# A change to a kernel

A Trainium2 kernel in raw Bass. Each change is traced through the code before it is run; then its result is given, and at the end why.

## The inputs

From the reference program:

~~~python
D_MODEL = 1024
BATCH = 1
SEQ = 256
DEPTH = 1
EPS = 1e-6
CONV_WIDTH = D_MODEL
CONV_K = 3
GDN_HEADS = 8
GDN_DK = 128
GDN_DV = 128
GDN_CONV_K = 4
GDN_CHUNK = 64
GDN_QK = GDN_HEADS * GDN_DK
GDN_VW = GDN_HEADS * GDN_DV
D_FF = 256 * ((8 * D_MODEL // 3 + 255) // 256)
FFN_CONV_K = 3
IN_SPLITS = (CONV_WIDTH, CONV_WIDTH, CONV_WIDTH, GDN_QK, GDN_QK, GDN_VW, GDN_VW, GDN_HEADS, GDN_HEADS, D_MODEL, D_MODEL)
IN_WIDTH = sum(IN_SPLITS)
N_HEADS_A = 8
HEAD_DIM_A = 64
ROPE_DIM_A = HEAD_DIM_A // 4
NOPE_DIM_A = HEAD_DIM_A - ROPE_DIM_A
KV_RANK = 128
IDX_HEADS = 8
IDX_DIM = 32
IDX_ROPE_DIM = IDX_DIM // 4
TOPK_MAX = 256
N_HEADS_B = 8
HEAD_DIM_B = 64
WIDTH_A = N_HEADS_A * HEAD_DIM_A
WIDTH_B = N_HEADS_B * HEAD_DIM_B
MIX_WIDTH = WIDTH_A + WIDTH_B
Q_BLOCK = 128
ROPE_THETA = 500000.0
PEER_HEADS = 8
N_KEYS = 128
N_EXPERTS = N_KEYS * N_KEYS
PEER_KEY_DIM = 128
PEER_TOPK = 16
PEER_CHUNK = 128
IN_COLS = sum(IN_SIZES)
_drawn_inputs = setup_inputs
def setup_inputs(seed=0):
    out = dict(first_inputs(seed))
    for name, value in second_inputs(seed + 1).items():
        if name != "x":
            out[name + "_2"] = value
    return out
def setup_inputs(seed=0):
    import zlib
    import numpy as np
    out = dict(_drawn_inputs(seed))
    spreads = {}
    factors = {'gdn_norm_g': 5.913,
     'norm_ffn_g': 3.335,
     'g_mix_2': 2.732,
     'g_kv_2': 7.882,
     'g_out_a_2': 8.0,
     'g_out_b_2': 8.0,
     'g_ffn_2': 5.813}
    for name, (base, spread) in spreads.items():
        noise = np.random.default_rng([zlib.crc32(name.encode()), seed]).standard_normal(out[name].shape)
        drawn = base * np.exp(spread * noise) if base else spread * noise
        out[name] = jnp.asarray(drawn.astype(out[name].dtype))
    for name, factor in factors.items():
        out[name] = (out[name] * factor).astype(out[name].dtype)
    return out
~~~

## The kernel

This version passes the check below. Parts that the changes do not touch are left out, as marked.

~~~python
from contextlib import ExitStack
import numpy as np
import concourse.bass as bass
from concourse import mybir
F32 = mybir.dt.float32
U32 = mybir.dt.uint32
I32 = mybir.dt.int32
ALU = mybir.AluOpType
ACT = mybir.ActivationFunctionType
AX = mybir.AxisListType
P = 128
S = 256
NT = S // P
D = 1024
KT = D // P
# ... lines 16 to 19 left out
TAKE, PK = 64, 16
THETA = 500000.0
TWO_PI = (6.28125, 0.0019350051879882812, 3.019915981956753e-07)
SLOTS, DIAGS, LAG = 6, 8, 2
FF = 2816
FT = FF // P
BANK = 512
# ... lines 27 to 42 left out
def constant_table():
# ... lines 44 to 54 left out
    key = np.arange(S)[None, :]
# ... lines 56 to 83 left out
NS = 3
UPS = FT // 2
INPUTS = """x norm_mix_g w_in conv_a_w gdn_conv_w gdn_A_log gdn_dt_bias gdn_norm_g w_a_out w_b_out w_o norm_ffn_g
w_up ffn_conv_w w_down norm_final_g c_2 positions_2 w_ada_2 b_ada_2 g_mix_2 w_in_2 g_kv_2 w_uk_2 w_uv_2 b_forget_2
g_out_a_2 g_out_b_2 w_out_2 g_ffn_2 w_peer_q_2 peer_keys1_2 peer_keys2_2 g_final_2""".split()
# ... lines 89 to 94 left out
score_used fb_dve fb_act cum_done lg_done exp_done pv_ready orow_done oss_done piece_used
wout_ready x3_done best_done soft_done eid_done gelu_done dot_done
# ... lines 97 to 102 left out
        self.n += 1
    def wait(self):
        self.eng.wait_ge(self.sem, self.n)
# ... lines 106 to 120 stand in the diff
    table, wide, at = {}, 4, PAIR0
    for name in names:
        if name == "|":
            wide = 2
            continue
        b = at % 4 if wide == 4 else len(table) % 2
        table[name] = (at, b, turns[b])
        turns[b] += 1
        at += 1
    return table
PAIR = pair_table()
NORM0 = 44
MOD0 = 48 + 2 * (UPS - 1)
# ... lines 134 to 140 stand in the diff
        for j in range(JOIN.get(g, 0)):
            free.insert(j, known)
            known += 1
        i = free.pop(0)
        free.append(i)
        turn, before = held.get(i, (0, None))
        table.append((i, turn, before))
        held[i] = (turn + 1, g)
    return table
GATHER = slot_table()
def weight_blocks(A):
    w_in = A["w_in"][0].rearrange("(k p) n -> p k n", p=P)
    at = {"bg": 0, "cg": 1024, "xv": 2048, "q": 3072, "k": 4096, "v": 5120, "z": 6144, "ga": 7184, "gb": 8208}
# ... lines 154 to 158 left out
    def inp(name, half):
        c = at[name] + half * BANK
# ... lines 161 to 163 left out
    add("ab", w_in[:, :, 7168:7184], KT, 16, "ab_ready", 1)
    inp("z", 0), inp("z", 1)
    for half in range(2):
# ... lines 167 to 171 left out
        for half in range(2):
# ... lines 173 to 176 left out
    for m in range(UPS):
# ... lines 178 to 180 left out
        if m % 2 == 0 and m >= 2:
            add("down", down[:, 2 * m - 4:2 * m, :], 4, D, "down_ready", 2)
    add("down", down[:, FT - 2:FT, :], 2, D, "down_ready", 0)
# ... lines 184 to 212 stand in the diff
    with ctx:
        def sb(name, shape, dt=F32):
            return ctx.enter_context(nc.sbuf_tensor(name, shape, dt))
# ... lines 216 to 219 left out
        x = sb("x", [P, NT, D])
        xc = sb("xc", [P, D + NT * D])
        hT = sb("hT", [P, KT, S])
# ... lines 223 to 236 left out
        xn = xc[:, D:].rearrange("p (t d) -> p t d", t=NT)
        ident = cst[:, C_ID:C_ID + P]
        ones = cst[:, C_ONE:C_ONE + P]
        def region(kb, n):
            return arena[:, kb * 256:kb * 256 + n]
        def tiles(kb):
# ... lines 243 to 267 left out
        nfg = region(90, D)
        ada = [region(34 + 16 * i, 4096).rearrange("p (k n) -> p k n", k=KT) for i in range(2)]
        acc = region(66, 6 * D)
        csil = sb("csil", [P, KT])
        modc = sb("modc", [P, 2, KT])
        modb = region(34, 4 * D).rearrange("p (m n) -> p m n", m=4)
        ka = region(0, 4 * S).rearrange("p (f s) -> p f s", f=4)
        kb = region(4, 4 * S).rearrange("p (f s) -> p f s", f=4)
        va = region(8, NT * BANK).rearrange("p (t n) -> p t n", t=NT)
        vb = region(12, NT * BANK).rearrange("p (t n) -> p t n", t=NT)
        ikT = region(16, S)
# ... lines 279 to 285 stand in the diff
        ikrep = region(27, 2 * P)[:, P:2 * P]
        rtmp = region(28, 4 * 72).rearrange("p (m n) -> p m n", m=4)
# ... lines 288 to 303 left out
        gffn, gfin, keys = region(82, D), region(82, D), region(86, P)
# ... lines 305 to 321 left out
        spare = region(28, D)
# ... lines 323 to 326 left out
        g_in = [sem(f"g_in{i}") for i in range(SLOTS + sum(JOIN.values()))]
# ... lines 328 to 330 left out
        landed = [16 * sum(2 if b[0] in ("up", "ab") else 1 for b in blocks[i % NS:i + 1:NS]) for i in range(len(blocks))]
        def slot(i):
            k, n = blocks[i][2:4]
            return wr[i % NS][:, 0:k * n].rearrange("p (k n) -> p k n", k=k)
        ab = wr[6 % NS][:, 0:KT * (32 + H)].rearrange("p (k n) -> p k n", k=KT)
        pieces = [A[f"piece{j}"] for j in range(len(PIECE_FROM))]
        wpq0 = next(i for i, b in enumerate(blocks) if b[0] == "wpq")
        gring = [wr[(wpq0 + i // 2 - 1) % NS][:, (i % 2) * 2 * D:(i % 2 + 1) * 2 * D] for i in range(SLOTS)]
        gring += [xc[:, 0:2 * D]] + [region(kb0, 2 * D) for kb0 in (8, 19, 70, 50, 58)]
        def piece_at(j):
            n = PIECE_FROM[j][2]
# ... lines 342 to 347 stand in the diff
            return bank[PAIR[name][1]]
        def emptied(eng, name):
            _, b, turn = PAIR[name]
            eng.wait_ge(bank_free[b], turn + 1)
        def empties(name):
            return bank_free[PAIR[name][1]]
# ... lines 354 to 358 left out
        def _(sp):
# ... lines 360 to 375 left out
            for i, (name, src, k, cols, _, _) in enumerate(blocks):
# ... lines 377 to 383 left out
                if name == "ab":
                    for g in range(2):
                        sp.dma_start(ab[:, :, 32 * g:32 * g + H], src[:, :, g * H:(g + 1) * H]).then_inc(w_in[i % NS], 16)
# ... lines 387 to 390 left out
                else:
                    sp.dma_start(slot(i), src).then_inc(w_in[i % NS], 16)
# ... lines 393 to 408 left out
                if name == "tok":
# ... lines 410 to 412 left out
                    sp.dma_start(fbw[:, :, :], A["w_in_2"][0].rearrange("(k p) n -> p k n", p=P)[:, :, 2488:2496]).then_inc(s["small_in"], 16)
                    sp.wait_ge(s["pair_ready"], MOD0 + 9)
                    sp.dma_start(gffn, A["g_ffn_2"][0].partition_broadcast(P)).then_inc(s["ffg_in"], 16)
                    for n, key in enumerate(("peer_keys1_2", "peer_keys2_2")):
                        sp.dma_start(keys[:, n * 64:(n + 1) * 64], A[key][0]).then_inc(s["ffg_in"], 16)
# ... lines 418 to 437 left out
        def _(pe):
            pairs = [0]
            def weights(i):
                pe.wait_ge(w_in[i % NS], landed[i])
# ... lines 442 to 478 left out
            def wide_by_tile(i, act, first):
                for t in range(NT):
                    if t:
                        turn_tile(1)
                    for b in range(2):
                        pe.wait_ge(bank_free[(first + 2 * t + b) % 4], first // 4 + 1)
# ... lines 485 to 662 left out
            for m in range(UPS):
# ... lines 664 to 670 left out
                for step in downs:
# ... lines 672 to 674 left out
                    for t in range(NT):
                        for r in range(2):
                            f = 2 * step + r
                            for n in range(2):
                                row = 2 * (step % 2) + r
                                mm = nc.tensor.matmul(bank[4 + 2 * n + t][:, :], act_ffn[:, f, t * P:(t + 1) * P],
                                                      slot(i)[:, row, n * BANK:(n + 1) * BANK],
# ... lines 682 to 691 left out
            assert blocks[i][0] == "tok" and pairs[0] == PAIR0
            at = {"tok": i, "qb": i + 1, "kb": i + 2, "qa": i + 3, "vb": i + 4, "wout": i + 5, "wpq": i + 7}
            assert i + 9 == len(blocks)
            tiles_of = [slice(t * P, (t + 1) * P) for t in range(NT)]
            def claim_bank(name):
                place, b, turn = PAIR[name]
                assert place == pairs[0], name
                pairs[0] += 1
                pe.wait_ge(bank_free[b], turn)
                return bank[b]
            def landed_piece(j):
                pe.wait_ge(p_in[j % 2], 16 * (j // 2 + 1))
                return piece_at(j)
            def turn(name, t, k0, rows_done):
                pe.wait_ge(s["xn_done"], rows_done)
                o = claim_bank(name)
# ... lines 708 to 738 stand in the diff
                                              start=k == 0, stop=k == KT - 1)
                mm.then_inc(s["pair_ready"], 1)
            def forget(t):
                o = claim_bank(f"fb{t}")
                pe.wait_ge(s["small_in"], 48)
                for k in range(KT):
                    mm = nc.tensor.matmul(o[0:H, 0:P], fbw[:, k, :], hT[:, k, tiles_of[t]], start=k == 0, stop=k == KT - 1)
                mm.then_inc(s["pair_ready"], 1)
            def index_rows(t):
                pe.wait_ge(s["lat_done"], t + 1)
                o = claim_bank(f"idx{t}")
                for j, src in enumerate((tokp[:, 144:272], tokp[:, 272:400], ikrep, latn)):
                    mm = nc.tensor.transpose(o[:, j * P:(j + 1) * P], src, ident)
                mm.then_inc(s["pair_ready"], 1)
            def index_scores(t, j):
                emptied(pe, f"idx{t}")
                o = claim_bank(f"sc{t}{'abcd'[j]}")
# ... lines 756 to 760 left out
            def queries_a(t):
                pe.wait_ge(s["rope_done"], 3 * t + 3)
                o = claim_bank(f"qr{t}")
                for f in range(4):
                    mm = nc.tensor.transpose(o[:, f * P:(f + 1) * P], qtok[:, f * P:(f + 1) * P], ident)
                mm.then_inc(s["pair_ready"], 1)
            def keys_a(t):
                emptied(pe, f"idx{t}")
                o = claim_bank(f"kn{t}")
# ... lines 770 to 774 left out
            def values_a(t):
                o = claim_bank(f"va{t}")
                nc.tensor.matmul(o[:, :], latT, wuv, start=True, stop=True).then_inc(s["pair_ready"], 1)
            def logits(t, unit):
                n = (t + 1) * P
                br, pr = unit < 4, unit % 4
                if unit == 0:
                    emptied(pe, f"kb{t}b")
                    pe.wait_ge(s["cum_done"], t + 1)
                if unit == 4:
# ... lines 785 to 795 stand in the diff
                                              start=False, stop=True, skip_group_check=True)
                mm.then_inc(s["pair_ready"], 1)
            def turned(t, unit):
                pe.wait_ge(s["exp_done"], 2 * (UNITS * t + unit + 1))
                o = claim_bank(f"pT{t}{unit}")
# ... lines 801 to 804 left out
                        mm = nc.tensor.transpose(o[:, j * P:(j + 1) * P], lgs[t][:, unit % ring, f, b * P:(b + 1) * P], ident)
                mm.then_inc(s["pair_ready"], 1)
# ... lines 807 to 813 stand in the diff
                        for b in (2, 3):
                            pe.wait_ge(bank_free[b], max(v[2] for v in PAIR.values() if v[1] == b) + 1)
                if unit == 4:
                    emptied(pe, f"va{t}")
                emptied(pe, f"pT{t}{unit}")
                src = vb if br else va
                for f, h in enumerate(att_heads(pr)):
                    for b in range(t + 1):
                        j = f * (t + 1) + b
                        mm = nc.tensor.matmul(bank[(4, 2)[t] + br][:, h * 64:(h + 1) * 64], pTs[t][:, unit % (4, 2)[t], j * P:(j + 1) * P],
                                              src[:, b, h * 64:(h + 1) * 64], start=b == 0, stop=b == t)
                mm.then_inc(s["pv_ready"], 1)
            def peer_queries(t, j):
                o = claim_bank(f"pq{t}{j}")
                if t == 0:
                    weights(at["wpq"] + j // 2)
                    w = slot(at["wpq"] + j // 2)[:, :, (j % 2) * 2 * P:(j % 2 + 1) * 2 * P]
                else:
                    w = landed_piece(PIECE["wpq"] + j)
                for f in range(2):
                    for k in range(KT):
                        mm = nc.tensor.matmul(o[:, f * P:(f + 1) * P], w[:, k, f * P:(f + 1) * P], hT[:, k, tiles_of[t]],
                                              start=k == 0, stop=k == KT - 1)
                mm.then_inc(s["pair_ready"], 1)
            def key_scores(t, j):
                emptied(pe, f"pq{t}{j}")
                for half in range(2):
                    o = claim_bank(f"ks{t}{j}{'ab'[half]}")
# ... lines 842 to 846 left out
            def until(tick):
                while summed[0] < min(tick - LAG, SETS):
                    n = summed[0]
                    summed[0] += 1
                    t, c = divmod(n, P)
                    slot_of, filling, _ = GATHER[n]
                    if n == P:
                        emptied(pe, "ks13a")
                        emptied(pe, "ks13b")
                    pe.wait_ge(g_in[slot_of], 16 * (filling + 1))
                    pe.wait_ge(s["diag_done"], n + 1)
                    for half in range(2):
                        mm = nc.tensor.matmul(bank[(6, 0)[t] + half][:, :], diag[:, n % DIAGS, :],
                                              gring[slot_of][:, D + half * BANK:D + (half + 1) * BANK], start=c == 0, stop=c == P - 1)
                        if n == SETS - 1 and half == 0:
                            mm.then_inc(s["half_done"], 1)
                    mm.then_inc(s["pe_used"], 1)
            for t in range(NT):
                for step in range(UPS - 3, UPS):
                    if t == 0 and step != UPS - 2:
                        weights(downs_at + (step == UPS - 1))
                    if t == 1 and step == UPS - 1:
                        turn("h0a", 0, 0, 5)
                        turn("h0b", 0, 4, 5)
                    pe.wait_ge(s["act_done"], step + 1)
                    for r in range(2):
                        f = 2 * step + r
                        row = 2 * (step % 2) + r
                        for n in range(2):
                            mm = nc.tensor.matmul(bank[4 + 2 * n + t][:, :], act_ffn[:, f, t * P:(t + 1) * P],
                                                  slot(downs_at + (step == UPS - 1))[:, row, n * BANK:(n + 1) * BANK],
                                                  start=False, stop=f == FT - 1)
# ... lines 879 to 927 stand in the diff
                weights(at["wout"] + n)
                for k in range(4, KT):
                    nc.tensor.matmul(bank[6 + n][:, :], hT[:, k, tiles_of[0]], slot(at["wout"] + n)[:, k, :], start=k == 4, stop=False)
            turn("ma0", 0, 0, 8)
            emptied(pe, "ma0")
            for n in range(2):
# ... lines 934 to 942 stand in the diff
            emptied(pe, "g0b")
            for h, name in enumerate(("pqz", "pq00")):
                o = claim_bank(name)
                weights(at["wpq"])
                for k in range(KT):
                    mm = nc.tensor.matmul(o[:, 0:P], slot(at["wpq"])[:, k, h * P:(h + 1) * P], hT[:, k, tiles_of[0]],
                                          start=k == 0, stop=k == KT - 1)
                mm.then_inc(s["pair_ready"], 1)
            emptied(pe, "key")
            for h, (query, name) in enumerate((("pqz", "ksz"), ("pq00", "ks00"))):
                emptied(pe, query)
                for half in range(2):
                    o = claim_bank(name + "ab"[half])
                    r = slice(64 * half, 64 * half + 64)
                    nc.tensor.matmul(o[:, 0:P], qpT[r, h, :], keysT[r, :], start=True, stop=True).then_inc(s["pair_ready"], 1)
            forget(1)
            for j in range(1, 4):
                peer_queries(0, j)
# ... lines 961 to 985 stand in the diff
                    logits(1, step)
                if step == 1:
# ... lines 988 to 991 left out
                    mixed(1, step - 2)
            until(T_TURN)
# ... lines 994 to 1000 stand in the diff
                w = landed_piece(PIECE["wout"] + q)
                for k in range(KT):
                    mm = nc.tensor.matmul(bank[2 + q // 2][:, (q % 2) * 256:(q % 2 + 1) * 256], hT[:, k, tiles_of[1]], w[:, k, :],
                                          start=k == 0, stop=k == KT - 1)
                mm.then_inc(s["wout_ready" if q % 2 else "piece_used"], 1)
            until(T_QUERY - 2)
# ... lines 1007 to 1018 stand in the diff
        @block.scalar
        def _(act):
            chain = Chain(act, s["act_chain"])
            A_ = nc.scalar.activation
            def first_stats():
                A_(stat[:, 4:5], eps[:, 0:1], ACT.Sqrt)
                for t in range(NT):
# ... lines 1026 to 1028 left out
                    A_(stat[:, 4 + t:5 + t], stat[:, t:t + 1], ACT.Sqrt, scale=1.0 / D, bias=eps[:, 0:1]).then_inc(s["rt_done" if t else "rt0_done"], 1)
            def tile_stats(t, ready, each=2):
# ... lines 1031 to 1033 left out
                A_(stat[:, 4 + t:5 + t], stat[:, t:t + 1], ACT.Sqrt, scale=1.0 / D, bias=eps[:, 0:1]).then_inc(s["rt_done"], 1)
            def norm_evac(n, scale, bias=None):
                for b in range(2):
                    act.wait_ge(s["tr_done"], 4 * n + b + 1)
                    for f in range(2):
                        k = 2 * b + f
                        src = bank[4 + b][:, f * S:(f + 1) * S]
                        if bias is None:
                            A_(hT[:, k, :], src, ACT.Copy, scale=scale(k)).then_inc(s["hTa"], 1)
                        else:
                            A_(hT[:, k, :], src, ACT.Identity, scale=scale(k), bias=bias(k)).then_inc(s["hTa"], 1)
# ... lines 1045 to 1137 left out
            def turn_evac(name, t, scale, bias=None):
                act.wait_ge(s["pair_ready"], filled(name))
                for k in range(4):
                    src = bank_of(name)[:, k * P:(k + 1) * P]
                    dst = hT[:, (4 if name == f"mb{t}" else 0) + k, t * P:(t + 1) * P]
                    if bias is None:
                        ins = A_(dst, src, ACT.Copy, scale=scale(k))
                    else:
                        ins = A_(dst, src, ACT.Identity, scale=scale(k), bias=bias(k))
                    if k == 3:
                        ins.then_inc(empties(name), 1)
            def copy_bank(name, dst, cols, scale=1.0, func=ACT.Copy, first=0, free=True):
                act.wait_ge(s["pair_ready"], filled(name))
                src = bank_of(name)[:, first:first + cols]
                if len(dst.shape) == 3:
                    src = src.rearrange("p (a c) -> p a c", a=dst.shape[1])
                elif len(dst.shape) == 4:
                    src = src.rearrange("p (a b c) -> p a b c", a=dst.shape[1], b=dst.shape[2])
                ins = A_(dst, src, func, scale=scale)
                if free:
                    ins.then_inc(empties(name), 1)
            def mod_scale(k):
                return modc[:, 1, k:k + 1]
            def mod_shift(k):
                return modc[:, 0, k:k + 1]
            def latent_stats(t):
                emptied(act, f"tok{t}")
                chain(A_(rls[0][:, 0, 0, :], tokp[:, 0:P], ACT.Square, accum_out=stat[:, 8 + t:9 + t]))
                chain.wait()
                A_(stat[:, 10 + t:11 + t], stat[:, 8 + t:9 + t], ACT.Sqrt, scale=1.0 / P, bias=eps[:, 0:1]).then_inc(s["lat_rt"], 1)
# ... lines 1168 to 1172 left out
                A_(small[:, 3, c], small[:, 2, c], ACT.Ln, bias=1.0).then_inc(s["fb_act"], 1)
            def copy_index(t):
                copy_bank(f"idx{t}", iqT, 2 * P, free=False)
# ... lines 1176 to 1182 stand in the diff
                br, pr = int(unit < 4), unit % 4
                emptied(act, f"lg{t}{unit}")
                for f, h in enumerate(att_heads(pr)):
                    part = lgs[t][:, unit % (4, 2)[t], f, :]
                    c = (2 * br + t) * H + h
                    m = 2 * (UNITS * t + unit) + f
                    A_(part, part, ACT.Exp, scale=-1.0, bias=amax[:, m:m + 1], accum_out=ssum[:, c:c + 1]).then_inc(s["exp_done"], 1)
# ... lines 1190 to 1195 left out
            def branch_stats(t, br):
                c = 2 * t + 1 - br
                act.wait_ge(s["orow_done"], c + 1)
                chain(A_(rls[0].rearrange("p r u s -> p (r u s)")[:, 0:BANK], xn[:, t, br * BANK:(br + 1) * BANK], ACT.Square,
                         accum_out=stat[:, 16 + c:17 + c]))
                chain.wait()
                A_(stat[:, 20 + c:21 + c], stat[:, 16 + c:17 + c], ACT.Sqrt, scale=1.0 / BANK, bias=eps[:, 0:1]).then_inc(s["oss_done"], 1)
# ... lines 1203 to 1205 left out
            def copy_peer(t, j):
                copy_bank(f"pq{t}{j}", qpT[:, 2 * j:2 * j + 2, :], 2 * P)
            def copy_scores(t, j):
                for half in range(2):
                    copy_bank(f"ks{t}{j}{'ab'[half]}", scr[t][:, half, 2 * j:2 * j + 2, :], 2 * P)
# ... lines 1211 to 1221 left out
            def until(tick):
                while laid[0] < min(tick - 1, SETS):
                    n = laid[0]
                    laid[0] += 1
                    if n % PK == 5 and n // PK + 1 < 2 * H:
                        soften(n // PK + 1)
                    if n == P + 40:
                        tile_stats(0, "x_final")
                    expert_gelu(n)
            tile_stats(0, "x2_done")
            tile_stats(0, "fin_done", 1)
            turn_evac("h0a", 0, mod_scale, mod_shift)
            tile_stats(1, "x2_done")
            tile_stats(1, "fin_done", 1)
            copy_bank("tok0", tokp, 440)
            latent_stats(0)
# ... lines 1238 to 1275 stand in the diff
            copy_bank("pqz", qpT[:, 0, :], P)
            copy_bank("pq00", qpT[:, 1, :], P)
            for h, name in enumerate(("ksz", "ks00")):
                for half in range(2):
                    copy_bank(name + "ab"[half], scr[0][:, half, h, :], P)
# ... lines 1281 to 1283 left out
                if j == 1:
                    soften(0)
# ... lines 1286 to 1314 stand in the diff
                    copy_bank("qr1", qa, BANK)
                if step >= 1:
# ... lines 1317 to 1320 left out
                    branch_stats(1, 1)
            until(att_tick(UNITS + 1) + 3)
# ... lines 1323 to 1337 stand in the diff
            for half in range(2):
                act.wait_ge(s["x_final"], 3 + half)
# ... lines 1340 to 1342 left out
                if half == 0:
                    chain(A_(amax[:, 3:4], amax[:, 1:2], ACT.Identity, scale=1.0 / D, bias=eps[:, 0:1]))
                    chain.wait()
            A_(stat[:, 5:6], amax[:, 2:3], ACT.Sqrt, scale=1.0 / D, bias=amax[:, 3:4]).then_inc(s["rt_done"], 1)
        @block.vector
        def _(dve):
# ... lines 1349 to 1356 left out
            def norm_evac(n, scale, bias=None):
                for b in range(2, 4):
                    dve.wait_ge(s["tr_done"], 4 * n + b + 1)
                    for f in range(2):
                        k = 2 * b + f
                        V.tensor_scalar(hT[:, k, :], bank[4 + b][:, f * S:(f + 1) * S], scale(k),
# ... lines 1363 to 1410 left out
            first, last = slice(0, 12), slice(12, 24)
# ... lines 1412 to 1545 left out
            for n in range(8):
# ... lines 1547 to 1550 left out
                if n < 4:
                    scale, dst = Gtok[:, t, H + h0:H + h0 + 4], Vb[:, 4 * g:4 * g + 4, :]
                elif t == 0:
                    scale, dst = DT[:, h0:h0 + 4, P - 1], Kd[:, h0:h0 + 4, :]
                else:
                    scale, dst = kbs[:, h0:h0 + 4], Kb[:, h0:h0 + 4, :]
                V.tensor_tensor(dst, src, scale.unsqueeze(2).to_broadcast([P, 4, P]), ALU.mult).then_inc(s["tok_done"], 1)
# ... lines 1558 to 1655 left out
            def turn_evac(name, t):
                dve.wait_ge(s["pair_ready"], filled(name))
                for k in range(4, KT):
                    ins = V.tensor_scalar(hT[:, k, t * P:(t + 1) * P], bank_of(name)[:, (k - 4) * P:(k - 3) * P],
                                          modc[:, 1, k:k + 1], modc[:, 0, k:k + 1], ALU.mult, ALU.add)
                    if k == KT - 1:
                        ins.then_inc(empties(name), 1)
# ... lines 1663 to 1675 left out
            def rotate_tok(t):
# ... lines 1677 to 1687 left out
                V.tensor_scalar(latn, tokp[:, 0:P], stat[:, 12 + t:13 + t], None, ALU.mult).then_inc(s["lat_done"], 1)
            def rotate_q(t):
                emptied(dve, f"qa{t}")
                rotate(t, qtok.rearrange("p (h n) -> p h n", h=H), H, ROPE // 2, 0)
# ... lines 1692 to 1708 left out
            def index_sum(t, j):
                n = (t + 1) * P
                emptied(dve, f"sc{t}{'abcd'[j]}")
                part = score[:, 0:n]
                for b in range(2):
                    src = rls[t][:, j % (4, 2)[t], b, :]
                    w = iws[:, t, 4 * b + j:4 * b + j + 1]
                    if j == 0 and b == 0:
                        ins = V.tensor_scalar(part, src, w, None, ALU.mult)
                    else:
                        ins = V.scalar_tensor_tensor(out=part, in0=src, scalar=w, in1=part, op0=ALU.mult, op1=ALU.add)
                    if b:
                        ins.then_inc(s["score_used"], 1)
                        dve.wait_ge(s["score_used"], 4 * t + j + 1)
                    else:
                        chain(ins)
                        chain.wait()
# ... lines 1726 to 1742 left out
            def mask_logits(t, unit):
                ring, n, name = (4, 2)[t], (t + 1) * P, f"lg{t}{unit}"
                dve.wait_ge(s["pair_ready"], filled(name))
                if unit >= ring:
                    dve.wait_ge(s["pair_ready"], filled(f"pT{t}{unit - ring}"))
                for f in range(2):
                    m = 2 * (UNITS * t + unit) + f
                    ins = V.tensor_tensor_reduce(lgs[t][:, unit % ring, f, :], bank_of(name)[:, f * n:(f + 1) * n],
                                                 neg[t] if unit < 4 else negA[:, 0:n], -1.0, -FAR, ALU.add, ALU.min, amax[:, m:m + 1])
                    if f:
                        ins.then_inc(empties(name), 1)
# ... lines 1754 to 1798 left out
            def route(head, step):
                t, h = divmod(head, H)
                cols = slice(h * PK, (h + 1) * PK)
                halves = range(2)
                first, second = slice(0, 8), slice(8, PK)
# ... lines 1804 to 1844 left out
                if step == 9:
                    chain.wait()
                    chain(V.max_index(bpos[:, second], best[:, second], sums))
                    V.tensor_scalar(gsoft[:, t, cols], best[:, 0:PK], best[:, 0:1], None, ALU.subtract).then_inc(s["best_done"], 1)
# ... lines 1849 to 1872 left out
                if step == 16:
                    chain.wait()
                    V.tensor_copy(eid[:, t, cols], pick[:, 0, 0:PK]).then_inc(s["eid_done"], 1)
# ... lines 1876 to 1894 left out
            def until(tick):
                while dotted[0] < min(tick, SETS):
                    n = dotted[0]
                    dotted[0] += 1
                    t, c = divmod(n, P)
                    if n < 5:
                        for step in (range(9), (9, 10), (11, 12), (13, 14), (15, 16))[n]:
                            route(1, step)
                    if n == LAG:
                        for step in range(3):
                            softmax_sum(0, step)
                    if n >= PK + 4 and (n - 4) % PK == 0 and (n - 4) // PK + 1 < 2 * H:
                        route((n - 4) // PK + 1, STEPS - 1)
                    if n >= 4 and 2 <= (n - 4) // PK + 2 < 2 * H:
                        route((n - 4) // PK + 2, (n - 4) % PK)
                    if n % PK in (8, 9, 10) and n // PK + 1 < 2 * H:
                        softmax_sum(n // PK + 1, n % PK - 8)
                    if n == P + 36:
                        gated_add(0, "pe_used", (P, P), 3, "x_final", (6, 7))
                    if n == P + 52:
                        finish(0)
                    if c == 0:
                        dve.wait_ge(s["h2_done"], t + 1)
                    slot_of, filling, _ = GATHER[n]
                    dve.wait_ge(g_in[slot_of], 16 * (filling + 1))
                    V.tensor_tensor_reduce(gring[slot_of][:, 0:D], h2[t], gring[slot_of][:, 0:D], 1.0, 0.0, ALU.mult, ALU.add,
                                           dots[:, t, c:c + 1]).then_inc(s["dot_done"], 1)
            finish_block(0)
            turn_evac("h0b", 0)
# ... lines 1924 to 1928 left out
            forget_logits(0)
            dve.wait_ge(s["ffg_in"], 48)
# ... lines 1931 to 1936 stand in the diff
            mask_scores(0)
            take_round(0)
            mask_logits(0, 0)
            take_round(0)
            mask_logits(0, 1)
            for _ in range(3):
                take_round(0)
            rotate_q(0)
            mask_logits(0, 2)
            for _ in range(3):
                take_round(0)
            mask_taken(0)
            mask_logits(0, 3)
            mask_logits(0, 4)
            mask_logits(0, 5)
            branch_rows(0, 1)
            mask_logits(0, 6)
# ... lines 1954 to 1960 stand in the diff
            peer_rows(0)
            peer_evac(0)
            rotate_tok(1)
# ... lines 1964 to 1985 stand in the diff
                if unit == 4:
                    mask_taken(1)
                mask_logits(1, unit)
# ... lines 1989 to 1998 left out
            branch_rows(1, 0)
            until(att_tick(UNITS + 1) + 5)
# ... lines 2001 to 2009 stand in the diff
            until(SETS)
            dve.wait_ge(s["half_done"], 1)
# ... lines 2012 to 2026 left out
        def _(pool):
# ... lines 2028 to 2068 left out
            for n in range(SETS):
# ... lines 2070 to 2074 left out
                if n == 0:
                    pool.wait_ge(s["wout_ready"], 2)
                elif n == 2:
                    pool.wait_ge(s["pair_ready"], filled("pq01"))
                elif n == 4:
                    pool.wait_ge(s["pair_ready"], filled("pq03"))
# ... lines 2081 to 2116 left out
~~~

## The check

Each version is built for the chip and then run in the instruction-level simulator with its race detector on. The run must end, and the outputs must be finite and agree with the reference within bounds. A version can fail by a data race, a semaphore race, a deadlock, NaN or inf, wrong values, a read of memory that it has not written, or a refusal by the build. The simulator fills memory that was never written with NaN and refuses most reads of bytes that still belong to an earlier tile.

## Change 1, to the kernel above

~~~diff
--- before.py
+++ after.py
@@ -106,15 +106,15 @@
 PAIR0 = 79
 UNITS = 8
 STEPS = 17
-T_TURN, T_WOUT, T_QUERY = 74, 76, 93
+T_TURN, T_WOUT, T_QUERY = 72, 74, 94
 def att_tick(step):
-    return 32 + 4 * step
+    return 20 + 5 * step
 def att_heads(pr):
     return (4 * (pr % 2) + pr // 2, 4 * (pr % 2) + pr // 2 + 2)
 def pair_table():
-    names = ("h0a h0b tok0 fb0 key qb0a idx0 qb0b sc0a sc0b sc0c sc0d kb0a kb0b lg00 lg01 qa0 lg02 pT00 kn0 va0 lg03 pT01 pT02 qr0 pT03 vb0 "
-             "lg04 lg05 pT04 lg06 pT05 lg07 pT06 pT07 h1a h1b mb0 ma0 tok1 g0a g0b pqz pq00 ksza kszb ks00a ks00b fb1 pq01 ks01a ks01b pq02 ks02a ks02b pq03 ks03a ks03b "
-             "idx1 qb1a qb1b sc1a sc1b kb1a kb1b sc1c sc1d qa1 kn1 va1 vb1 | "
+    names = ("h0a h0b tok0 fb0 key qb0a idx0 h1a h1b qb0b sc0a sc0b sc0c sc0d tok1 kb0a kb0b lg00 lg01 qb1a lg02 pT00 qa0 kn0 va0 lg03 pT01 qb1b "
+             "pT02 qr0 pT03 kb1a vb0 lg04 lg05 pT04 kb1b lg06 pT05 qa1 lg07 pT06 pT07 vb1a mb0 ma0 vb1b g0a g0b pqz pq00 ksza kszb ks00a ks00b fb1 "
+             "pq01 ks01a ks01b pq02 ks02a ks02b pq03 ks03a ks03b idx1 sc1a sc1b sc1c sc1d kn1 va1 | "
              "lg10 lg11 qr1 pT10 lg12 pT11 lg13 pT12 lg14 pT13 lg15 pT14 lg16 pT15 lg17 pT16 pT17 mb1 ma1 g1a g1b "
              "pq10 ks10a ks10b pq11 ks11a ks11b pq12 ks12a ks12b pq13 ks13a ks13b").split()
     turns = [len(range(b, PAIR0, 4)) for b in range(4)]
@@ -134,7 +134,7 @@
 def up_pair(m, g):
     return 48 + 2 * m + g + (9 if m == UPS - 1 else 0)
 ADA_AT = {1: [0], 2: [1, 2], 3: [3], 4: [4, 5], 5: [6], 6: [7, 8], 7: [9], 8: [10, 11]}
-JOIN = {SLOTS: 1, 82: 3, 116: 2}
+JOIN = {SLOTS: 1, 78: 3, 120: 2}
 def slot_table():
     free, table, held, known = list(range(SLOTS)), [], {}, SLOTS
     for g in range(SETS):
@@ -184,29 +184,25 @@
     w2 = A["w_in_2"][0].rearrange("(k p) n -> p k n", p=P)
     def until(name, src, n, signal, count):
         out.append((name, src, KT, n, signal, count))
-    until("tok", w2[:, :, 512:952], 440, "pair_ready", PAIR["tok0"][0] + 1)
-    until("qb", w2[:, :, 952:1464], BANK, "pair_ready", PAIR["qb0b"][0] + 1)
-    until("kb", w2[:, :, 1464:1976], BANK, "pair_ready", PAIR["kb0b"][0] + 1)
-    until("qa", w2[:, :, 0:512], BANK, "pair_ready", PAIR["qa0"][0] + 1)
-    until("vb", w2[:, :, 1976:2488], BANK, "pair_ready", PAIR["vb0"][0] + 1)
+    until("tok", w2[:, :, 512:952], 440, "pair_ready", PAIR["tok1"][0] + 1)
+    until("qb", w2[:, :, 952:1464], BANK, "pair_ready", PAIR["qb1b"][0] + 1)
+    until("kb", w2[:, :, 1464:1976], BANK, "pair_ready", PAIR["kb1b"][0] + 1)
+    until("qa", w2[:, :, 0:512], BANK, "pair_ready", PAIR["qa1"][0] + 1)
+    until("vb", w2[:, :, 1976:2488], BANK, "pair_ready", PAIR["vb1b"][0] + 1)
     for name, w in (("wout", "w_out_2"), ("wpq", "w_peer_q_2")):
         for half in range(2):
             src = A[w][0].rearrange("(k p) n -> p k n", p=P)[:, :, half * BANK:(half + 1) * BANK]
             until(name, src, BANK, *(("wout_ready", half + 1) if name == "wout" else ("pair_ready", PAIR[f"pq0{2 * half + 1}"][0] + 1)))
     return out
-PIECE_FROM = [("w_in_2", 512, 220), ("w_in_2", 732, 220)]
-PIECE_FROM += [("w_in_2", c + h, 256) for c in (952, 1464, 0, 1976) for h in (0, 256)]
-PIECE_FROM += [(w, c, 256) for w in ("w_out_2", "w_peer_q_2") for c in range(0, D, 256)]
+PIECE_FROM = [(w, c, 256) for w in ("w_out_2", "w_peer_q_2") for c in range(0, D, 256)]
 def piece_rows(inputs):
     out = []
     for w, c, n in PIECE_FROM:
         block = inputs[w][0][:, c:c + n].reshape(KT, P, n)
         out.append(np.ascontiguousarray(block.transpose(1, 0, 2).reshape(P, KT * n)))
     return out
-PIECE = {"tok": 0, "qb": 2, "kb": 4, "qa": 6, "vb": 8, "wout": 10, "wpq": 14}
-PIECE_DONE = [("piece_used", 1)] + [("pair_ready", PAIR[n][0] + 1) for n in ("tok1", "qb1a", "qb1b", "kb1a", "kb1b")] + [
-    ("piece_used", 2), ("pair_ready", PAIR["qa1"][0] + 1), ("piece_used", 3), ("pair_ready", PAIR["vb1"][0] + 1),
-    ("piece_used", 4), ("wout_ready", 3), ("piece_used", 5), ("wout_ready", 4)] + [
+PIECE = {"wout": 0, "wpq": 4}
+PIECE_DONE = [("piece_used", 1), ("wout_ready", 3), ("piece_used", 2), ("wout_ready", 4)] + [
     ("pair_ready", PAIR[f"pq1{j}"][0] + 1) for j in range(4)]
 def program(nc, A, out):
     ctx = ExitStack()
@@ -279,7 +275,7 @@
         iqT = region(17, 2 * P).rearrange("p (b s) -> p b s", b=2)
         latT, latn = region(18, 2 * P)[:, 0:P], region(18, 2 * P)[:, P:2 * P]
         qa = region(19, 4 * P).rearrange("p (f s) -> p f s", f=4)
-        qb = region(21, 4 * P).rearrange("p (f s) -> p f s", f=4)
+        qbs = [[region(21, 2 * P), region(22, 2 * P)], [region(33, 2 * P), region(95, 2 * P)]]
         tokp = region(23, 440)
         qtok = region(25, BANK)
         krp = region(27, P).rearrange("p (f n) -> p f n", f=2)
@@ -342,6 +338,8 @@
             return piece[j % 2][:, 0:KT * n].rearrange("p (k n) -> p k n", k=KT)
         def piece_land(j):
             return piece[j % 2][:, 0:KT * PIECE_FROM[j][2]]
+        def qb_rows(t, f):
+            return qbs[t][f // 2][:, (f % 2) * P:(f % 2 + 1) * P]
         def filled(name):
             return PAIR[name][0] + 1
         def bank_of(name):
@@ -708,31 +706,17 @@
                 for j in range(4):
                     mm = nc.tensor.transpose(o[:, j * P:(j + 1) * P], xn[:, t, (k0 + j) * P:(k0 + j + 1) * P], ident)
                 mm.then_inc(s["pair_ready"], 1)
-            def by_token(t, name, cols, between=0):
-                o = claim_bank(f"{name}{t}")
-                if t == 0:
-                    weights(at[name])
-                    for k in range(KT):
-                        mm = nc.tensor.matmul(o[:, 0:2 * cols], hT[:, k, tiles_of[t]], slot(at[name])[:, k, :],
-                                              start=k == 0, stop=k == KT - 1)
-                else:
-                    for half in range(2):
-                        if half:
-                            until(between)
-                        w = landed_piece(PIECE[name] + half)
-                        for k in range(KT):
-                            mm = nc.tensor.matmul(o[:, half * cols:(half + 1) * cols], hT[:, k, tiles_of[t]], w[:, k, :],
-                                                  start=k == 0, stop=k == KT - 1)
-                        if half == 0:
-                            mm.then_inc(s["piece_used"], 1)
+            def by_token(t, name, first, cols, claimed=None):
+                o = claim_bank(claimed or f"{name}{t}")
+                weights(at[name])
+                for k in range(KT):
+                    mm = nc.tensor.matmul(o[:, 0:cols], hT[:, k, tiles_of[t]], slot(at[name])[:, k, first:first + cols],
+                                          start=k == 0, stop=k == KT - 1)
                 mm.then_inc(s["pair_ready"], 1)
             def by_feature(t, name, half):
                 o = claim_bank(f"{name}{t}{'ab'[half]}")
-                if t == 0:
-                    weights(at[name])
-                    w = slot(at[name])[:, :, half * 2 * P:(half + 1) * 2 * P]
-                else:
-                    w = landed_piece(PIECE[name] + half)
+                weights(at[name])
+                w = slot(at[name])[:, :, half * 2 * P:(half + 1) * 2 * P]
                 for f in range(2):
                     for k in range(KT):
                         mm = nc.tensor.matmul(o[:, f * P:(f + 1) * P], w[:, k, f * P:(f + 1) * P], hT[:, k, tiles_of[t]],
@@ -785,11 +769,12 @@
                     emptied(pe, f"kn{t}")
                     emptied(pe, f"qr{t}")
                 o = claim_bank(f"lg{t}{unit}")
-                q, k = (qb, kb) if br else (qa, ka)
+                k = kb if br else ka
                 for f, h in enumerate(att_heads(pr)):
                     r = 64 * (h % 2)
                     c = slice(f * n, (f + 1) * n)
-                    mm = nc.tensor.matmul(o[:, c], q[r:r + 64, h // 2, :], k[r:r + 64, h // 2, 0:n], start=True, stop=not br,
+                    q = qb_rows(t, h // 2) if br else qa[:, h // 2, :]
+                    mm = nc.tensor.matmul(o[:, c], q[r:r + 64, :], k[r:r + 64, h // 2, 0:n], start=True, stop=not br,
                                           skip_group_check=True)
                     if br:
                         mm = nc.tensor.matmul(o[:, c], cst[0:H, C_SEL + h * P:C_SEL + (h + 1) * P], small[:, 6, 0:n],
@@ -807,7 +792,7 @@
             def mixed(t, unit):
                 br, pr = unit < 4, unit % 4
                 if unit == 0:
-                    emptied(pe, f"vb{t}")
+                    emptied(pe, ("vb0", "vb1b")[t])
                     if t == 0:
                         pe.wait_ge(s["x2_done"], 4)
                     else:
@@ -879,49 +864,58 @@
                 mm.then_inc(s["down_ready"], 1)
             emptied(pe, "h0a")
             emptied(pe, "h0b")
-            by_token(0, "tok", 220)
+            by_token(0, "tok", 0, 440)
             forget(0)
             pe.wait_ge(s["ffg_in"], 48)
             o = claim_bank("key")
             nc.tensor.transpose(o[:, 0:P], keys, ident).then_inc(s["pair_ready"], 1)
             by_feature(0, "qb", 0)
             index_rows(0)
+            turn("h1a", 1, 0, 6)
+            turn("h1b", 1, 4, 6)
             by_feature(0, "qb", 1)
             for j in range(4):
                 index_scores(0, j)
+            emptied(pe, "h1a")
+            emptied(pe, "h1b")
+            by_token(1, "tok", 0, 440)
             by_feature(0, "kb", 0)
             by_feature(0, "kb", 1)
             logits(0, 0)
             logits(0, 1)
-            by_token(0, "qa", 256)
+            by_feature(1, "qb", 0)
             logits(0, 2)
             turned(0, 0)
+            by_token(0, "qa", 0, 512)
             keys_a(0)
             values_a(0)
             logits(0, 3)
             turned(0, 1)
+            by_feature(1, "qb", 1)
             turned(0, 2)
             queries_a(0)
             turned(0, 3)
-            by_token(0, "vb", 256)
+            by_feature(1, "kb", 0)
+            by_token(0, "vb", 0, 512)
             logits(0, 4)
             mixed(0, 0)
             mixed(0, 1)
             logits(0, 5)
             turned(0, 4)
+            by_feature(1, "kb", 1)
             mixed(0, 2)
             mixed(0, 3)
             logits(0, 6)
             turned(0, 5)
             mixed(0, 4)
+            by_token(1, "qa", 0, 512)
             logits(0, 7)
             turned(0, 6)
             mixed(0, 5)
             turned(0, 7)
             mixed(0, 6)
+            by_token(1, "vb", 0, 256, "vb1a")
             mixed(0, 7)
-            turn("h1a", 1, 0, 6)
-            turn("h1b", 1, 4, 6)
             turn("mb0", 0, 4, 7)
             emptied(pe, "mb0")
             for n in range(2):
@@ -934,9 +928,7 @@
                 for k in range(4):
                     mm = nc.tensor.matmul(bank[6 + n][:, :], hT[:, k, tiles_of[0]], slot(at["wout"] + n)[:, k, :], start=False, stop=k == 3)
                 mm.then_inc(s["wout_ready"], 1)
-            emptied(pe, "h1a")
-            emptied(pe, "h1b")
-            by_token(1, "tok", 220)
+            by_token(1, "vb", 256, 256, "vb1b")
             turn("g0a", 0, 0, 9)
             turn("g0b", 0, 4, 10)
             emptied(pe, "g0a")
@@ -961,25 +953,15 @@
                 key_scores(0, j)
             until(3)
             index_rows(1)
-            until(6)
-            by_feature(1, "qb", 0)
             until(9)
-            by_feature(1, "qb", 1)
-            until(12)
             index_scores(1, 0)
             index_scores(1, 1)
-            until(16)
-            by_feature(1, "kb", 0)
-            until(19)
-            by_feature(1, "kb", 1)
+            until(13)
             index_scores(1, 2)
             index_scores(1, 3)
-            until(22)
-            by_token(1, "qa", 256, 25)
+            until(16)
             keys_a(1)
             values_a(1)
-            until(28)
-            by_token(1, "vb", 256, 31)
             for step in range(UNITS + 2):
                 until(att_tick(step))
                 if step < UNITS:
@@ -994,7 +976,7 @@
             turn("mb1", 1, 4, 11)
             turn("ma1", 1, 0, 12)
             for q in range(4):
-                until(T_WOUT + 3 * q)
+                until(T_WOUT + 4 * q)
                 if q == 0:
                     emptied(pe, "mb1")
                     emptied(pe, "ma1")
@@ -1007,12 +989,12 @@
             turn("g1a", 1, 0, 13)
             turn("g1b", 1, 4, 14)
             for j in range(4):
-                until(T_QUERY + 3 * j)
+                until(T_QUERY + 4 * j)
                 if j == 0:
                     emptied(pe, "g1a")
                     emptied(pe, "g1b")
                 peer_queries(1, j)
-                until(T_QUERY + 3 * j + 3)
+                until(T_QUERY + 4 * j + 3)
                 key_scores(1, j)
             assert pairs[0] == PAIR0 + len(PAIR)
             until(SETS + LAG)
@@ -1176,7 +1158,7 @@
                 copy_bank(f"idx{t}", ikT[:, t * P:(t + 1) * P], P, first=2 * P, free=False)
                 copy_bank(f"idx{t}", latT, P, scale=vcol("g_kv_2", 0), first=3 * P)
             def copy_q(t, half):
-                copy_bank(f"qb{t}{'ab'[half]}", qb[:, 2 * half:2 * half + 2, :], 2 * P, scale=0.125)
+                copy_bank(f"qb{t}{'ab'[half]}", qbs[t][half], 2 * P, scale=0.125)
             def copy_k(t, half):
                 copy_bank(f"kb{t}{'ab'[half]}", kb[:, 2 * half:2 * half + 2, t * P:(t + 1) * P], 2 * P)
             def exps(t, unit):
@@ -1238,38 +1220,45 @@
             forget(0)
             copy_q(0, 0)
             copy_index(0)
+            turn_evac("h1a", 1, mod_scale, mod_shift)
             copy_q(0, 1)
             for j in range(4):
                 copy_bank(f"sc0{'abcd'[j]}", rls[0][:, j, :, :], 2 * P, scale=IDX ** -0.5, func=ACT.Relu)
+            copy_bank("tok1", tokp, 440)
             copy_k(0, 0)
             copy_k(0, 1)
             exps(0, 0)
             exps(0, 1)
-            copy_bank("qa0", qtok, BANK, scale=0.125)
+            copy_q(1, 0)
             copy_turned(0, 0)
             exps(0, 2)
+            copy_bank("qa0", qtok, BANK, scale=0.125)
             copy_bank("kn0", ka[:, :, 0:P], BANK)
             copy_bank("va0", va[:, 0, :], BANK)
             copy_turned(0, 1)
             exps(0, 3)
+            copy_q(1, 1)
             copy_turned(0, 2)
             copy_bank("qr0", qa, BANK)
             copy_turned(0, 3)
+            copy_k(1, 0)
             copy_bank("vb0", vb[:, 0, :], BANK)
             exps(0, 4)
             exps(0, 5)
             copy_turned(0, 4)
+            copy_k(1, 1)
             exps(0, 6)
             copy_turned(0, 5)
+            copy_bank("qa1", qtok, BANK, scale=0.125)
             exps(0, 7)
             copy_turned(0, 6)
             copy_turned(0, 7)
             branch_stats(0, 1)
-            turn_evac("h1a", 1, mod_scale, mod_shift)
+            copy_bank("vb1a", vb[:, 1, 0:256], 256)
             turn_evac("mb0", 0, lambda k: vcol("g_out_b_2", k))
             branch_stats(0, 0)
             tile_stats(0, "x3_done")
-            copy_bank("tok1", tokp, 440)
+            copy_bank("vb1b", vb[:, 1, 256:512], 256)
             copy_bank("g0a", hT[:, 0:4, 0:P], BANK)
             latent_stats(1)
             copy_rows(0)
@@ -1286,29 +1275,19 @@
             until(6)
             copy_index(1)
             forget(1)
-            until(9)
-            copy_q(1, 0)
             until(12)
-            copy_q(1, 1)
-            until(15)
             def copy_relu(j):
                 if j >= 2:
                     act.wait_ge(s["score_used"], 4 + j - 1)
                 copy_bank(f"sc1{'abcd'[j]}", rls[1][:, j % 2, :, :], 2 * S, scale=IDX ** -0.5, func=ACT.Relu)
             copy_relu(0)
             copy_relu(1)
-            until(19)
-            copy_k(1, 0)
-            until(22)
-            copy_k(1, 1)
+            until(16)
             copy_relu(2)
             copy_relu(3)
-            until(28)
-            copy_bank("qa1", qtok, BANK, scale=0.125)
+            until(19)
             copy_bank("kn1", ka[:, :, P:S], BANK)
             copy_bank("va1", va[:, 1, :], BANK)
-            until(34)
-            copy_bank("vb1", vb[:, 1, :], BANK)
             for step in range(UNITS + 1):
                 until(att_tick(step) + 3)
                 if step == 1:
@@ -1323,15 +1302,15 @@
             branch_stats(1, 0)
             until(T_TURN + 2)
             turn_evac("mb1", 1, lambda k: vcol("g_out_b_2", k))
-            until(T_WOUT + 12)
+            until(T_WOUT + 15)
             tile_stats(1, "x3_done")
             until(T_QUERY - 1)
             copy_bank("g1a", hT[:, 0:4, P:S], BANK)
             copy_rows(1)
             for j in range(4):
-                until(T_QUERY + 3 * j + 2)
+                until(T_QUERY + 4 * j + 2)
                 copy_peer(1, j)
-                until(T_QUERY + 3 * j + 5)
+                until(T_QUERY + 4 * j + 5)
                 copy_scores(1, j)
             until(SETS + 1)
             chain(A_(amax[:, 0:1], eps[:, 0:1], ACT.Sqrt))
@@ -1931,6 +1910,7 @@
             chain(V.scalar_tensor_tensor(out=modb[:, 2, :], in0=modb[:, 2, :], scalar=1.0, in1=gffn, op0=ALU.add, op1=ALU.mult))
             dve.wait_ge(s["pair_ready"], filled("key"))
             V.tensor_copy(keysT[:, :], bank_of("key")[:, 0:P]).then_inc(empties("key"), 1)
+            turn_evac("h1b", 1)
             forget_sums(0)
             for j in range(4):
                 index_sum(0, j)
@@ -1954,7 +1934,6 @@
             mask_logits(0, 7)
             branch_norm(0, 1)
             branch_rows(0, 0)
-            turn_evac("h1b", 1)
             branch_norm(0, 0)
             gain_evac(0)
             gated_add(0, "wout_ready", (1, 2), 0, "x3_done", (6, 7))
@@ -1964,22 +1943,22 @@
             for step in range(STEPS):
                 route(0, step)
             forget_logits(1)
-            until(16)
+            until(8)
+            rotate_q(1)
+            until(10)
             forget_sums(1)
+            until(13)
+            index_sum(1, 0)
+            until(14)
+            index_sum(1, 1)
             until(17)
-            index_sum(1, 0)
+            index_sum(1, 2)
             until(18)
-            index_sum(1, 1)
-            until(24)
-            index_sum(1, 2)
-            until(25)
             index_sum(1, 3)
             mask_scores(1)
             for n in range(2):
-                until(27 + 2 * n)
+                until(20 + n)
                 take_round(1)
-            until(31)
-            rotate_q(1)
             until(att_tick(0) + 2)
             for unit in range(UNITS):
                 until(att_tick(unit) + 2)
@@ -2001,9 +1980,9 @@
             branch_norm(1, 0)
             until(T_TURN + 2)
             gain_evac(1)
-            until(T_WOUT + 11)
+            until(T_WOUT + 14)
             gated_add(1, "wout_ready", (3, 4), 0, "x3_done", (2, 3))
-            until(T_WOUT + 13)
+            until(T_WOUT + 16)
             peer_rows(1)
             until(T_QUERY - 1)
             peer_evac(1)
~~~

### Trace

**Step 1. The hunks in diff order.**
- Constants and `pair_table`: `T_TURN, T_WOUT, T_QUERY` become 72, 74, 94; `att_tick` becomes 20 + 5·step. Tile-1 names move into tile 0's stretch and `vb1` splits into `vb1a`/`vb1b`, so PSUM banks 0 to 3 are reassigned.
- `JOIN`: gather slots join at sets 78 and 120.
- `weight_blocks`: the five projection blocks are released by tile 1's last use. `PIECE_FROM` drops to 8 pieces, and `PIECE`/`PIECE_DONE` follow.
- `qb` becomes `qbs`: regions 21, 22, 33 and 95, 256 floats each; `qb_rows` indexes them.
- `by_token`/`by_feature` read `slot(at[name])` for both tiles. `logits` uses `qb_rows`, and `mixed` waits for `vb0`/`vb1b`.
- TensorE order: `h1a`, `h1b`, `tok1`, `qb1*`, `kb1*`, `qa1` and `vb1*` are woven into tile 0's attention; later ticks are renumbered.
- ScalarE order: the matching evacuations move, and `copy_bank("qa0", ...)` also moves.
- VectorE order: `turn_evac("h1b", 1)` moves up, `rotate_q(1)` moves to `until(8)`, and ticks are renumbered.

**Step 2. Does the name table match the TensorE order?** PAIR0 = 79, so bank = place % 4.
- First trips: h0a is bank 3, h0b 0, tok0 1, fb0 2, key 3, qb0a 0, idx0 1, h1a 2, h1b 3, qb0b 0. The calls claim them in this order.
- Middle: sc0a..d 1, 2, 3, 0; tok1 1; kb0a 2; kb0b 3; lg00 0; lg01 1; qb1a 2; lg02 3; pT00 0; qa0 1; kn0 2; va0 3; lg03 0. The calls agree, with `by_token(0, "qa", 0, 512)` after `turned(0, 0)`.
- End of the wide part: idx1, sc1a..d, kn1, va1 give 72 names, so lg10 takes bank 0 (it was 1 with 71 names). The narrow part still alternates 0 and 1.

The assertion `place == pairs[0]` holds in every printed call.

**Step 3. Weight ring, NS = 3.** Block i+3 (qa) needs tok released at tok1, claimed before qa0. vb needs qb1b, before vb0. wout half 0 needs kb1b, half 1 needs qa1, and wpq half 0 needs vb1b, which precedes `pqz`. No load waits for a use behind it. Pieces: `piece_used` rises at q = 0 and q = 2, matching counts 1 and 2 in the new `PIECE_DONE`. The DMA loops that consume it are left out.

**Step 4. Is `tokp` overwritten too early by tok1?** `copy_bank("tok1", tokp, 440)` waits `pair_ready` ≥ filled("tok1"). TensorE reads `tokp` in `index_rows(0)`, earlier in its order, and matmuls complete in program order. `index_rows(0)` itself waits `lat_done` ≥ 1, incremented by the last printed line of `rotate_tok(0)`. Those VectorE reads are therefore behind too; lines 1677 to 1687 are left out.

**Step 5. `hT` tile 1, `kb`, `vb` and `qbs`.** h1 goes to columns P:2P of `hT`, while tile 0's projections read 0:P. `kb[..., P:2P]` and `vb[:, 1]` lie apart from what tile 0 reads (n = 128). Regions 33 and 95 touch neither `spare` (28 to 32), `ada`/`modb` (from 34) nor `nfg` (90 to 94). Other regions and the arena size are left out. Each `qbs[t][half]` is written by `copy_q` before `logits(t, 0)` passes `emptied(pe, f"kb{t}b")`, since ScalarE is strict FIFO.

**Step 6. VectorE's early `turn_evac("h1b", 1)`.** It follows the `key` copy. h1b is bank 3, whose previous user is key, freed just above. h1a needs fb0's bank 2 and `xn_done` ≥ 6. The VectorE lines before this point are partly left out, but ScalarE passes `tile_stats(1, "fin_done", 1)` before tok0. Nothing printed closes a cycle here.

**Step 7. Does the moved qa0 copy still meet VectorE's order?** New ScalarE order:

`exps(0, 1)`, `copy_q(1, 0)`, `copy_turned(0, 0)`, `exps(0, 2)`, `copy_bank("qa0", qtok, BANK, scale=0.125)`.

Previously the qa0 copy stood directly after `exps(0, 1)`, ahead of `exps(0, 2)`.

VectorE's lines there are untouched: `mask_logits(0, 1)`, three `take_round(0)`, `rotate_q(0)`, `mask_logits(0, 2)`.

Numbers: bank 1 starts at turn 20 (len(range(1, 79, 4))): tok0 20, idx0 21, sc0a 22, tok1 23, lg01 24, qa0 25. Bank 3 starts at 19: h0a 19, key 20, h1b 21, sc0c 22, kb0b 23, lg02 24.

- `exps(0, 2)` begins with `emptied(act, "lg02")`: bank_free[3] ≥ 25. The 25th increment is `ins.then_inc(empties(name), 1)` in `mask_logits(0, 2)` on VectorE.
- `mask_logits(0, 2)` stands behind `rotate_q(0)`, which begins with `emptied(dve, "qa0")`: bank_free[1] ≥ 26.
- The 26th increment of bank_free[1] is the qa0 copy on ScalarE, behind `exps(0, 2)`.

Could another increment meet either wait? Bank 1's next user is pT01, whose `claim_bank` needs bank_free[1] ≥ 26. Bank 3's next is va0, which needs bank_free[3] ≥ 25. Neither can be filled or emptied first. Each engine executes its own waits in order, and the Trainium skill describes both queues as strict FIFO. TensorE cannot help: lg02 and qa0 may both be filled, and it then stops at va0's claim. The cycle is closed on every schedule.

**Step 8. Is anything earlier stuck or faulty?** exps(0, 0) and exps(0, 1) need `mask_logits(0, 0)` and `mask_logits(0, 1)`, both before `rotate_q(0)`. pT00 needs lg00 freed and exps(0, 0). qb1a uses bank 2 after kb0a. All proceed, so the run reaches Step 7.

**Step 9. The later places, briefly.** `rotate_q(1)` at `until(8)` finds qa1 already copied. `copy_relu(2)` waits `score_used` ≥ 5, reached by `index_sum(1, 0)` after `until(13)`. The attention ticks leave room: at tick T TensorE has summed to T−3, so seven slots allow gather T+4, and VectorE wants T+1. The Pool waits for the `JOIN` at 78 and 120 are left out. None of this is reached.

**Step 10. Weighing.** The possible faults in unseen lines (regions 33 and 95, Pool waits for 78) are uncertain and mostly later. The ScalarE and VectorE cycle over lg02 and qa0 is certain from printed lines and independent of timing. The forecast is that the run stops during tile 0's attention, with ScalarE waiting for bank 3, VectorE for bank 1 and TensorE at va0's claim.

Verdict before the run: it deadlocks (chance of passing: 3 in 100).

### Result

The version deadlocked.

~~~text
DeadlockException: Deadlock detected!
simulate(): machine quiescent with 37 timeline(s) still parked — deadlock:
  core 0 I-214: parked on SemWait { wait: SyncWait { sync_type: semaphore, id: 114, ant_name: Some("pair_ready"), wait_mode: sem_ge_imm, wait_value: Some(107), wait_reg: None }, receive_overhead_ns: 0 }
  core 0 I-2278: parked on SemWait { wait: SyncWait { sync_type: semaphore, id: 234, ant_name: Some("bank_free3"), wait_mode: sem_ge_imm, wait_value: Some(25), wait_reg: None }, receive_overhead_ns: 29 }
  core 0 I-4297: parked on SemWait { wait: SyncWait { sync_type: semaphore, id: 234, ant_name: Some("bank_free3"), wait_mode: sem_ge_imm, wait_value: Some(25), wait_reg: None }, receive_overhead_ns: 8 }
[cut]
~~~

## Trying a fix

Step 7 found this: both `bank_free3` waits for 25 match `exps(0, 2)` and the claim for va0. Pair_ready 107 is filled("qb1b"), behind them. The `qa0` copy must precede `exps(0, 2)`, as before; moving it there leaves the VectorE order alone. The message is cut.

~~~diff
--- before.py
+++ after.py
@@ -1232,6 +1232,6 @@
             copy_q(1, 0)
             copy_turned(0, 0)
+            copy_bank("qa0", qtok, BANK, scale=0.125)
             exps(0, 2)
-            copy_bank("qa0", qtok, BANK, scale=0.125)
             copy_bank("kn0", ka[:, :, 0:P], BANK)
             copy_bank("va0", va[:, 0, :], BANK)
~~~

TensorE fills qa0 after pT00, which needs only exps(0, 0). The copy then frees bank 1 for `rotate_q(0)`, `mask_logits(0, 2)` frees lg02, and both va0 and `exps(0, 2)` proceed. Recounting the later names up to g0b gives no second cycle. What remains is what the deadlock hid: left-out Pool waits for the slots joined at 78 and 120, the use of regions 33 and 95, and left-out readers of `tokp`. These look likely sound. Chance of passing: 80 in 100.

The patched version passed the check.

The pass confirms that the two-line reorder cures the deadlock and that nothing it hid fails the check; the patched version was not run on a chip. It gives up the `qa0` copy's place behind `exps(0, 2)`. "The `qa0` copy must precede `exps(0, 2)`" holds only for VectorE's present order: `mask_logits(0, 2)` before `rotate_q(0)` is another place to mend. "These look likely sound" was a guess at left-out lines.

## Why change 1 failed

The deciding rule comes from the code: each wait stands ahead, on its own engine, of the increment that the other needs. Before the change, the `qa0` copy stood directly after `exps(0, 1)`, so ScalarE supplied it before waiting for lg02. The Trainium skill's ScalarE and VectorE queues are strict FIFO, so a chip would hang too (not run).

The trace in hindsight. The forecast was right, and by the real cause. Step 7 decided it, and its turns and counts recount correctly. Steps 3, 4, 5, 6 and 9 rested partly on left-out lines: the DMA loops, part of `rotate_tok`, other regions and the arena size, earlier VectorE lines, and the Pool waits. The patched version differs from the failing one only in the order of two ScalarE lines, so those doubts, regions 33 and 95 and the joins at 78 and 120 among them, did not fail the check.

To carry over. When an increment, such as the one that ends an evacuation, is moved behind another wait on its engine, find which engine supplies that wait. Then check that the supplier does not itself wait, directly or through other engines, for the moved increment before it supplies its own.
